# A change to a kernel

A Trainium2 kernel in raw Bass. Each change is traced through the code before it is run; then its result is given, and at the end why.

## The inputs

From the reference program:

~~~python
D_MODEL = 1024
BATCH = 1
SEQ = 512
DEPTH = 1
CHUNK = 64
HEAD_DIM = 64
N_HEADS_FOX = 8
N_HEADS_CHUNK = 8
WIDTH_FOX = N_HEADS_FOX * HEAD_DIM
WIDTH_CHUNK = N_HEADS_CHUNK * HEAD_DIM
LEFT_CHUNKS = 8
BAND_CHUNKS = LEFT_CHUNKS + 1
REL_CLIP = 128
Q_BLOCK = 128
D_FF = 2816
CONV_WIDTH = 3
LN_EPS = 1e-5
N_MOD = 6
PROJ_SIZES = (WIDTH_FOX, WIDTH_FOX, WIDTH_FOX, N_HEADS_FOX,
              WIDTH_CHUNK, WIDTH_CHUNK, WIDTH_CHUNK, D_MODEL, D_MODEL)
PROJ_COLS = sum(PROJ_SIZES)
N_META = 16
EPS = 1e-6
ATT_HEADS = 8
ATT_KV_HEADS = 2
ATT_HEAD_DIM = 64
WINDOW = 128
WINDOW_CHUNKS = WINDOW // CHUNK
GLA_HEADS = 4
GLA_DK = 64
GLA_DV = 128
GLA_GATE_RANK = 16
GLA_GATE_TEMP = 16.0
ATT_Q = ATT_HEADS * ATT_HEAD_DIM
ATT_KV = ATT_KV_HEADS * ATT_HEAD_DIM
GLA_QK = GLA_HEADS * GLA_DK
GLA_V = GLA_HEADS * GLA_DV
SPLITS = (ATT_Q, ATT_KV, ATT_KV, GLA_QK, GLA_QK, GLA_V, GLA_V, GLA_GATE_RANK, D_MODEL, D_MODEL)
_drawn_inputs = setup_inputs
def setup_inputs(seed=0):
    out = dict(first_inputs(seed))
    for name, value in second_inputs(seed + 1).items():
        if name != "x":
            out[name + "_2"] = value
    return out
def setup_inputs(seed=0):
    import zlib
    import numpy as np
    out = dict(_drawn_inputs(seed))
    spreads = {}
    factors = {'rel_bias': 4.532,
     'conv_b': 8.0,
     'b_ada': 5.327,
     'ln1_b': 4.207,
     'ln2_b': 4.463,
     'ffn1_norm_2': 5.965,
     'mix_norm_2': 4.459,
     'gla_gate_b_2': 4.647,
     'gla_out_norm_2': 23.419,
     'att_sinks_2': 64.0,
     'ffn2_norm_2': 21.76}
    for name, (base, spread) in spreads.items():
        noise = np.random.default_rng([zlib.crc32(name.encode()), seed]).standard_normal(out[name].shape)
        drawn = base * np.exp(spread * noise) if base else spread * noise
        out[name] = __import__('jax').numpy.asarray(drawn.astype(out[name].dtype))
    for name, factor in factors.items():
        out[name] = (out[name] * factor).astype(out[name].dtype)
    return out
~~~

## The kernel

This version passes the check below. Parts that the changes do not touch are left out, as marked.

~~~python
from contextlib import ExitStack
import concourse.bass as bass
from concourse import mybir
FP32 = mybir.dt.float32
F32R = mybir.dt.float32r
BF16 = mybir.dt.bfloat16
ACT = mybir.ActivationFunctionType
ALU = mybir.AluOpType
AX = mybir.AxisListType
P = 128
D = 1024
KT = D // P
SEQ = 512
META = 16
TOK = SEQ + META
HALF = TOK // 2
NB = SEQ // P
HEAD = 64
HEADS = 8
CHUNK = 64
D_FF = 2816
FT = D_FF // P
FH = FT // 2
# ... lines 24 to 33 left out
LN_EPS = 1e-5
RMS_EPS = 1e-6
NEG = -1e30
WC = KT * 2 * P
# ... lines 38 to 51 left out
FRONT = [("Q", 0, 2), ("K", 0, 4), ("V", 0, 0), ("Q", 1, 3), ("K", 1, 5), ("V", 1, 1),
# ... lines 53 to 55 left out
LAG = 2
# ... lines 57 to 60 left out
BACK = [("low", 0, 0), ("Q", 0, 72), ("Q", 1, 73), ("KV", 0, 74), ("gq", 0, 75), ("gk", 0, 76), ("gv", 0, 77),
        ("gv", 1, 78), ("gr", 0, 79), ("gr", 1, 80), ("gate", 0, 81), ("gate", 1, 84), ("gate", 2, 87), ("gate", 3, 90)]
BATCH_OF = [0, 1, 2, 3, 5, 7, 9, 11, 13, 14, 15, 16, 17, 18]
# ... lines 64 to 80 left out
def slot_of(n, woven=WOVEN):
    done = 0
# ... lines 83 to 89 left out
        self.c, self.at, self.words, self.held, self.n = chunk, array_index, words, held, n_batches
def plan():
    stages, c, held, seen = {}, 0, [0, 0], {}
    for name, words, nb in STAGES:
# ... lines 94 to 100 left out
class At:
    def __init__(self, base, step=0, i=0):
        self.base, self.step, self.i = base, step, i
    def __add__(self, k):
        return At(self.base + k, self.step, self.i)
    @property
    def n(self):
        return self.step * self.i + self.base if self.step else self.base
    @property
    def half(self):
        return (self.step // 2) * self.i + self.base // 2 if self.step else self.base // 2
    @property
    def odd(self):
        return self.base % 2
def build_program(nc, wts, wfg, wlow, wdown, wada, cond, vecs, xT, metaT, gate_w, band_rel, cf, cb, cw, cs, out):
    st, words = plan()
    n_chunks = len(words)
    with ExitStack() as ctx:
        def sb(name, shape, dt, scope=ctx):
            return scope.enter_context(nc.sbuf_tensor(name, shape, dt))
        sems = {}
        def sem(name):
            if name not in sems:
                sems[name] = ctx.enter_context(nc.semaphore(name))
            return sems[name]
        W_raw = sb("W_raw", [P, 2, WC], FP32)
        W_hi = sb("W_hi", [P, 2, WC], F32R)
        W_lo = sb("W_lo", [P, 2, WC], F32R)
# ... lines 129 to 131 left out
        X = sb("X", [P, KT, TOK], FP32)
        H_hi = sb("H_hi", [P, KT, TOK], F32R)
        with ExitStack() as over:
            SQ = sb("SQ", [P, KT, TOK], FP32, over)
        H_lo = sb("H_lo", [P, KT, TOK], F32R)
        T = sb("T", [P, 3 * 2 * TOK], FP32)
        V = sb("V", [P, VEC_COLS], FP32)
        CF = sb("CF", [P, 3 * P], FP32)
        mod = sb("mod", [P, ADA], FP32)
        mod1 = sb("mod1", [P, ADA], FP32)
        inv_d = sb("inv_d", [P, P], FP32)
        eps_ln = sb("eps_ln", [P, 1], FP32)
# ... lines 144 to 151 left out
        BAND = T[:, 0:2 * D].rearrange("p (h c) -> p h c", h=HEADS)
# ... lines 153 to 156 left out
        ident, exch, tri = CF[:, 0:P], CF[:, P:2 * P], CF[:, 2 * P:3 * P]
# ... lines 158 to 160 left out
        with ExitStack() as over:
            N1 = sb("N1", [P, KT, TOK], FP32, over)
            N2 = sb("N2", [P, KT, TOK], FP32, over)
# ... lines 164 to 187 left out
        with ExitStack() as over:
            sb("ring_below", [P, 2 * (4 * 2 * SEQ + NB * 4 * P) + 3 * SEQ + ADA_PAIR * SEQ], FP32, over)
            ring_0 = sb("ring_0", [P, D], FP32, over)
            sb("ring_between", [P, ADA_PAIR * SEQ], FP32, over)
            ring_1 = sb("ring_1", [P, D], FP32, over)
            A_ring = (ring_0, ring_1)
        with ExitStack() as over:
# ... lines 195 to 200 stand in the diff
            GB = sb("GB", [P, KT, SEQ], FP32, over)
            KL = sb("KL", [P, NB + 1, 2 * P], FP32, over)
            S = sb("S", [P, 2, GLA_CHUNKS, P], FP32, over)
            AM = sb("AM", [P, 2, NB, P], FP32, over)
            LE = sb("LE", [P, 2, TOK], FP32, over)
            LL = sb("LL", [P, 2, TOK], FP32, over)
            LV = sb("LV", [P, NB + 1, SEQ], FP32, over)
            GR = sb("GR", [P, GLA_HEADS, SEQ], FP32, over)
# ... lines 209 to 229 left out
        PS = ctx.enter_context(nc.psum_tensor("PS", [P, 8, 512], FP32))
        w_loaded = [sem("w_loaded0"), sem("w_loaded1")]
        w_hi, w_lo = sem("w_hi"), sem("w_lo")
        w_used = sem("w_used")
        psum_free = [sem("psum_free0"), sem("psum_free1")]
        def vec(name, k=0, n=1):
            return V[:, bass.ds(k + VEC_AT[name], n)]
        def free_at(s, b):
            return psum_free[b.odd], b.half + s.held[b.odd]
        def pview(b, m, tok):
            bank = 4 * b.odd + 2 * m
            return PS[:, bank:bank + 1, :] if tok == SEQ else PS[:, bank:bank + 2, 0:HALF]
# ... lines 242 to 271 left out
        def rows_of(half):
            return slice(HEAD * half, HEAD * half + HEAD)
        def front_bank(k, m):
            return 2 * (k % 2) + m
        def back_bank(b, m):
            return 2 * (b % 2) + m
        def back_halves(b):
            return PS[:, back_bank(b, 0):back_bank(b, 0) + 2, 0:HALF]
# ... lines 280 to 285 stand in the diff
                self.gain, self.bias, self.to, self.src_ready = gain, bias, to, src_ready
            def sem(self, what):
                return sem(f"{self.family}_{what}")
            @property
# ... lines 290 to 295 stand in the diff
                    return self.sums if self.to == "late" else 0
                if (what == "scaled" and self.to in ("N", "late")) or (what == "rounded" and self.to not in ("H", "late")):
                    return 0
                return KT if what in ("centred", "squared", "scaled", "rounded", "done") else 1
            def reach(self, what, value):
                return self.sem(what), value + sum(m.count(what) for m in norms[:self.number] if m.family == self.family)
            def src(self, k):
                return X[:, k, self.at:self.at + self.tok]
            def centred(self, k):
                return N1[:, k, 0:self.tok] if self.center and self.number else self.src(k)
# ... lines 306 to 318 left out
        def modv1(name):
            return lambda k: mod1[:, MODCOL[name] + k:MODCOL[name] + k + 1]
# ... lines 321 to 332 left out
        LN_IN, LN_1, LN_MID, LN_2, RMS_1, RMS_MIX, RMS_2, RMS_OUT = norms
        def wait_src(eng, n, k):
            if n.src_ready is None:
                eng.wait_ge(sem(f"x_loaded{k // 4}"), 16)
            elif isinstance(n.src_ready, int):
                eng.wait_ge(*norms[n.src_ready].reach("done", k + 1))
            else:
                eng.wait_ge(sem("residual"), RESIDUAL[n.src_ready] + k + 1)
        def kv_at(m, n):
            bank = 4 + 2 * m + (n - 1) % 2
            col = 3 if n == 0 else (n - 1) // 2
# ... lines 344 to 356 left out
            return A_low[:, t, :] if t < ADA_LOW else A_high[:, t - ADA_LOW, :]
        def first_mod(tile, s0, g):
            return tile[:, 0:ADA_FIRST].rearrange("p (s k) -> p s k", s=2)[:, s0:2, 4 * g:4 * g + 4]
        def retire(ins, s, b):
            return ins.then_inc(psum_free[b.odd], 1)
# ... lines 362 to 369 stand in the diff
            with eng.Fori(0, n - 1) as i:
                round_of(i, 2, s.words[0])
            round_of(n - 1, 2, after)
        def walk(eng, split, s, n, per, body, after_first=None, ahead=False):
            end = s.c + n * per
            after = words[end] if end < n_chunks else 0
            def chunks_of_round(i, step, size_after, skip=False):
                for k in range(per):
                    nxt = At(s.c + k + 1, step, i)
                    size = s.words[0] if k < per - 1 else size_after
# ... lines 380 to 401 left out
        def _(sp):
            def load(src, c):
# ... lines 404 to 406 left out
                sp.dma_start(W_raw[:, c.odd, 0:n], src).then_inc(w_loaded[c.odd], 16)
# ... lines 408 to 479 left out
        def _(pe):
            def mm(*a, **kw):
                return nc.tensor.matmul(*a, **kw)
            def chunk_ready(c):
                pe.wait_ge(w_lo, (c + 1).n)
            def group_free(s, b):
                sm, v = free_at(s, b)
                if not (isinstance(v, int) and v == 0):
                    pe.wait_ge(sm, v)
            def tile_ready(ready, k):
                if ready is not None:
                    pe.wait_ge(*ready(k))
            def normed(n):
                return lambda k: n.reach("done", k + 1)
            def merged(name):
                return lambda k: (sem("merged_lo"), MERGED[name] + k // 2 + 2 + (name == "merge2"))
            def feature_tile(outs, slot, off, stride, ks, act_hi, act_lo, start=True, stop=True, ready=None):
                for n, k in enumerate(ks):
                    tile_ready(ready, k)
                    a = off + n * stride
                    wh, wl = W_hi[:, slot, a:a + P], W_lo[:, slot, a:a + P]
# ... lines 501 to 505 left out
            def token_tile(o, tok0, slot, off, stride, n_cols, ready=None):
                for k in range(KT):
                    tile_ready(ready, k)
                    a = off + k * stride
                    wh, wl = W_hi[:, slot, a:a + n_cols], W_lo[:, slot, a:a + n_cols]
# ... lines 511 to 517 left out
            def project(s, c, b, tok, at, act_hi=H_hi, act_lo=H_lo, tiles=2, ready=None, within_first=None,
                        before_second=None):
                chunk_ready(c)
                group_free(s, b)
                if ready is not None:
                    for k in range(KT):
                        tile_ready(ready, k)
                        for m in range(tiles):
                            a = (k * tiles + m) * P
                            wh, wl = W_hi[:, c.odd, a:a + P], W_lo[:, c.odd, a:a + P]
                            for n, (w, x) in enumerate(((wh, act_hi), (wh, act_lo), (wl, act_hi))):
                                for o, (t0, tn) in outs_of(b, m, tok, at):
                                    last = mm(o, w, x[:, k, t0:t0 + tn], start=k == 0 and n == 0, stop=k == KT - 1 and n == 2)
                    last.then_inc(w_used, 1)
                    return
                for m in range(tiles):
                    if m == 1 and before_second is not None:
                        before_second()
                    if m == 0 and within_first is not None:
                        n = 6 if tok == TOK else 2
                        feature_tile(outs_of(b, m, tok, at), c.odd, 0, tiles * P, range(n), act_hi, act_lo, stop=False)
                        within_first()
                        feature_tile(outs_of(b, m, tok, at), c.odd, n * tiles * P, tiles * P, range(n, KT), act_hi, act_lo, start=False)
                        continue
                    last = feature_tile(outs_of(b, m, tok, at), c.odd, m * P, tiles * P, range(KT), act_hi, act_lo)
                last.then_inc(w_used, 1)
# ... lines 544 to 549 left out
            def norm(n, after):
                for g in range(2):
                    if after[g]:
                        pe.wait_ge(psum_free[g], after[g])
                if n.center:
                    statistic(n, 4, n.src, lambda k: wait_src(pe, n, k), n.sem("mean"))
                statistic(n, 6, lambda k: SQ[:, k, 0:n.tok], lambda k: pe.wait_ge(*n.reach("squared", k + 1)), n.sem("variance"))
            def front_scores(t):
# ... lines 558 to 569 left out
                for o, n, _, _, _, _ in pair:
                    if fox:
                        last = mm(o[:, i * P:w], ident_b, causal_b, start=False, stop=True, skip_group_check=True)
                    else:
                        h = n - HEADS
                        bias = BAND[:, h, P:2 * P] if i == 0 else BAND[:, h, :]
# ... lines 576 to 617 left out
            def front_project(s, k, ready=None):
# ... lines 619 to 621 left out
                if FRONT[k][0] == "V":
                    for blk in range(NB):
                        o = PS[:, front_bank(k, blk // 2), blk % 2 * 256:blk % 2 * 256 + 256]
                        tok0 = META + blk * P
                        for kt in range(KT):
                            wh, wl = (w[:, c.odd, kt * 2 * P:(kt + 1) * 2 * P] for w in (W_hi, W_lo))
                            xh, xl = H_hi[:, kt, tok0:tok0 + P], H_lo[:, kt, tok0:tok0 + P]
# ... lines 629 to 632 left out
                else:
                    for m in range(2):
                        for kt in range(KT):
# ... lines 636 to 638 left out
                            wh, wl = W_hi[:, c.odd, a:a + P], W_lo[:, c.odd, a:a + P]
                            xh, xl = H_hi[:, kt, META:TOK], H_lo[:, kt, META:TOK]
# ... lines 641 to 645 left out
            def first_projections():
                def tile(k, kt):
                    for m in range(2):
                        a = kt * 2 * P + m * P
                        wh, wl = W_hi[:, k, a:a + P], W_lo[:, k, a:a + P]
                        xh, xl = H_hi[:, kt, META:TOK], H_lo[:, kt, META:TOK]
                        for n, (w, x) in enumerate(((wh, xh), (wh, xl), (wl, xh))):
                            last = mm(PS[:, front_bank(k, m), :], w, x, start=kt == 0 and n == 0, stop=kt == KT - 1 and n == 2)
                    return last
                chunk_ready(At(0))
                for kt in range(KT + LAG):
                    if kt < KT:
                        tile_ready(normed(LN_IN), kt)
                        last = tile(0, kt)
                        if kt == KT - 1:
                            last.then_inc(w_used, 1)
# ... lines 662 to 665 left out
                last.then_inc(w_used, 1)
            def win_scores(t):
# ... lines 668 to 675 left out
                for o, _, h, _, _, _ in pair:
# ... lines 677 to 679 left out
                    else:
                        if i >= 2:
                            mm(o[:, prev:prev + P], slope, CW[:, 0:P], start=False, stop=True, skip_group_check=True)
                        last = mm(o[:, own:own + P], slope, CW[:, P:2 * P], start=False, stop=True, skip_group_check=True)
                    last.then_inc(sem("att_scores"), 1)
            def win_output(phase):
                for half in range(2):
                    o = PS[:, PVOUT, half * 2 * P:(half + 1) * 2 * P]
                    for m, part in enumerate((PTM_hi, PTM_lo)):
                        mm(o, VW[0:META, NB, half, :], part[:, half, :], start=m == 0, stop=False)
                    values = win_values(phase)
                    for n, (j, at, to, w) in enumerate(values):
                        for m, part in enumerate((PTW_hi, PTW_lo)):
# ... lines 693 to 698 stand in the diff
                for o, (t0, tn) in n.outs(n.late_bank):
                    last = mm(o, inv_d[:, :], total[:, 0, t0:t0 + tn], start=True, stop=True)
                last.then_inc(n.sem("variance"), 1)
            def win_steps():
                for t in range(WIN_STEPS):
                    v = t - 3
                    if t == 1:
                        pe.wait_ge(sem("att_v"), 1)
                        for n in range(NB):
                            nc.tensor.transpose(PS[:, PVOUT, n * P:(n + 1) * P], VT[:, META + n * P:META + (n + 1) * P], ident)
# ... lines 709 to 711 left out
                        nc.tensor.transpose(PS[0:META, TURNED, 0:P], VT[:, 0:META], ident).then_inc(sem("att_v_turned"), 1)
# ... lines 713 to 749 left out
            def gla_states(s):
                pe.wait_ge(sem("kl_ready"), 1)
                pe.wait_ge(*free_at(s, At(14)))
                for m in range(2):
                    for n in (0, 1, 3, 5, 7, 2, 4, 6):
                        blk, r = (NB, slice(0, META)) if n == 0 else ((n - 1) // 2, rows_of((n - 1) % 2))
# ... lines 756 to 771 left out
            def gla_out(m):
                bank = 6 - 2 * m
# ... lines 774 to 822 left out
            def back_tokens(s, k, b, blocks, off, n_cols, out_of):
# ... lines 824 to 826 left out
                for blk in blocks:
                    tok0 = META + blk * P if blk < NB else 0
                    for kt in range(KT):
                        a = kt * 2 * P + off
                        wh, wl = W_hi[:, c.odd, a:a + n_cols], W_lo[:, c.odd, a:a + n_cols]
                        xh, xl = H_hi[:, kt, tok0:tok0 + P], H_lo[:, kt, tok0:tok0 + P]
# ... lines 833 to 838 left out
            def back_features(s, k, b, w_of, ready=None):
                group_free(s, At(b))
                for kt in range(KT):
                    tile_ready(ready, kt)
                    wh, wl = w_of(kt)
# ... lines 844 to 849 left out
            def back_project(s, k, ready=None):
                what, g, _ = BACK[k]
# ... lines 852 to 869 left out
                elif what == "gv":
                    bank = back_bank(b, 0)
# ... lines 872 to 876 left out
                else:
                    group_free(s, At(b))
                    for m in range(2):
                        for kt in range(KT):
                            wh, wl = weights(m * P, 2 * P)(kt)
                            xh, xl = H_hi[:, kt, META:TOK], H_lo[:, kt, META:TOK]
# ... lines 883 to 936 left out
            def project_all(name, n, tok, at, act_hi=H_hi, act_lo=H_lo, ready=None):
                s = st[name]
                if ready is not None:
                    for k in range(2):
                        project(s, At(s.c + k), At(k), tok, at, act_hi, act_lo, ready=ready if k == 0 else None)
                with pe.Fori(0 if ready is None else 1, n) as i:
                    for k in range(2):
                        project(s, At(s.c + k, 2, i), At(k, 2, i), tok, at, act_hi, act_lo)
            def down(name, tok, held):
                s = st[name]
                with pe.Fori(0, KT // 2) as i:
                    for b2 in range(2):
                        b = At(b2, 2, i)
                        for half in range(2):
# ... lines 951 to 954 left out
                            pe.wait_ge(sem("hidden_lo"), held + ((FH - 1) // 2 + 1 if half == 0 else FH))
                            ks = range(FH * half, FH * half + FH)
                            feature_tile(outs_of(b, 0, tok, 0), c.odd, 0, P, ks, G_hi, G_lo,
                                         start=half == 0, stop=half == 1).then_inc(w_used, 1)
# ... lines 959 to 962 left out
            for half in range(2):
                c = At(s.c + half)
                chunk_ready(c)
                last = feature_tile([(score_bank(1), (META, SEQ))], c.odd, 0, P, range(4 * half, 4 * half + 4),
                                    H_hi, H_lo, start=half == 0, stop=half == 1)
                last.then_inc(w_used, 1)
# ... lines 969 to 974 left out
            for t, _ in enumerate(front_steps()):
                for _ in range(WOVEN[t]):
                    next(dense, None)
            for _ in dense:
                pass
            s = st["merge1"]
            pe.wait_ge(psum_free[0], s.held[0])
# ... lines 982 to 991 stand in the diff
            down("down2", TOK, HIDDEN["up2"])
            back(st["back"])
            s = st["merge2"]
            pe.wait_ge(psum_free[0], s.held[0])
            pe.wait_ge(psum_free[1], s.held[1])
# ... lines 997 to 1000 left out
            project_all("out2", 2, SEQ, 0, M2_hi, M2_lo, ready=merged("merge2"))
# ... lines 1002 to 1005 left out
        def _(act):
            def activate(*a, **kw):
                return nc.scalar.activation(*a, **kw)
            def split(c, size):
                act.wait_ge(w_loaded[c.odd], (c.half + 1) * 16)
                if not (c.step == 0 and c.base < 2):
                    act.wait_ge(w_used, (c + -1).n)
                activate(W_hi[:, c.odd, 0:size], W_raw[:, c.odd, 0:size], ACT.Copy).then_inc(w_hi, 1)
            def used(c):
                act.wait_ge(w_used, (c + 1).n)
            def late_tile(n, k):
# ... lines 1017 to 1019 left out
                activate(H_hi[:, k, n.at:n.at + n.tok], n.src(k), ACT.Copy, scale=n.gain(k)).then_inc(n.sem("rounded"), 1)
            def late_squares(n, ks):
                for k in ks:
                    wait_src(act, n, k)
                    activate(N1[:, k, 0:n.tok], n.src(k), ACT.Square).then_inc(n.sem("squared"), 1)
            def square_of(k):
                n = RMS_MIX
                wait_src(act, n, k)
                if k == 0:
                    act.wait_ge(sem("hidden_prod"), HIDDEN["up2"] + FH + 1)
                if k >= 4:
                    act.wait_ge(*n.reach("added", k - 3))
                activate(square_tile(k), n.src(k), ACT.Square).then_inc(n.sem("squared"), 1)
# ... lines 1033 to 1035 left out
                         ).then_inc(n.sem("deviation"), 1)
            def norm(n, between=lambda: None, before_root=lambda: None, after_tile=lambda k: None):
# ... lines 1038 to 1040 left out
                        activate(SQ[:, k, 0:n.tok], n.centred(k), ACT.Square).then_inc(n.sem("squared"), 1)
# ... lines 1042 to 1046 left out
                        activate(SQ[:, k, 0:n.tok], n.src(k), ACT.Square).then_inc(n.sem("squared"), 1)
# ... lines 1048 to 1050 left out
                         ).then_inc(n.sem("deviation"), 1)
# ... lines 1052 to 1061 left out
                    ins.then_inc(n.sem("rounded" if n.to == "H" else "done"), 1)
# ... lines 1063 to 1101 left out
            def front_out(s, k):
                what, g, _ = FRONT[k]
                used(At(chunk_of(k)))
                src = PS[:, front_bank(k, 0):front_bank(k, 0) + 2, :]
# ... lines 1106 to 1291 left out
            def up_first(name):
                s = st[name]
                def body(i, step, k):
                    c, b = At(s.c + k, step, i), At(k, step, i)
                    if k == 1:
                        act.wait_ge(psum_free[0], i + (s.held[0] + 1))
# ... lines 1298 to 1301 left out
                    for m in range(2):
                        col = i * 2 + (k * FT + m)
                        activate((TA, TB)[k][:, m, 0:SEQ], PS[:, 4 * b.odd + 2 * m, :], ACT.Identity,
                                 bias=vec("conv_b", col), scale=vec("conv_w", col + 2 * 2 * FT)
# ... lines 1306 to 1310 left out
            def up_second(name, tok, n, squares_left):
                s = st[name]
                def root():
                    late_squares(n, squares_left)
                    split(At(s.c + 2), WC)
                    late_root(n)
                def body(i, step, k):
                    if k == 0:
                        act.wait_ge(psum_free[0], i + (s.held[0] + 1))
                        activate(TA[:, :, 0:tok], TA[:, :, 0:tok], ACT.Silu).then_inc(sem("hidden_silu"), 1)
                    else:
# ... lines 1322 to 1327 stand in the diff
                    if k == 0:
                        if name == "out1":
                            act.wait_ge(sem("x_again"), 16)
                        activate(X[:, bass.ds(i * (KT // n), KT // n), META:TOK], X[:, bass.ds(i * (KT // n), KT // n), META:TOK],
                                 ACT.Copy, scale=ALPHA).then_inc(sem(f"{name}_alpha"), 1)
                walk(act, split, s, n, per, body, ahead=name == "down1")
            def only_split(name, n, per):
                walk(act, split, st[name], n, per, lambda i, step, k: None)
# ... lines 1336 to 1356 left out
            activate(F[:, 1, :], F[:, 1, :], ACT.Ln, bias=one[0:HEADS, :]).then_inc(sem("gate_log"), 1)
            split(At(5), words[5])
            act.wait_ge(sem("fox_scan"), 1)
            for at in (0, HEAD):
                ins = activate(F2[at:at + HEADS, :], F[:, 2, :], ACT.Copy)
            ins.then_inc(sem("fox_decay_hi"), 1)
            weave(front_steps(), front_dense(s))
            act.wait_ge(sem("ada_used"), ADA)
# ... lines 1365 to 1372 stand in the diff
            up_second("up2", TOK, RMS_1, range(KT))
            s = st["down2"]
            for f in range(KT):
                for half in range(2):
                    split(At(s.c + 2 * f + half + 1), words[s.c + 2 * f + half + 1])
# ... lines 1378 to 1381 left out
            split(At(st["back"].c + 1), WC)
# ... lines 1383 to 1396 left out
        def _(dve):
            vector = nc.vector
            def split(c, size):
                dve.wait_ge(w_hi, (c + 1).n)
                vector.tensor_tensor(W_lo[:, c.odd, 0:size], W_raw[:, c.odd, 0:size],
                                     W_hi[:, c.odd, 0:size].bitcast(FP32), ALU.subtract).then_inc(w_lo, 1)
            def used(c):
                dve.wait_ge(w_used, (c + 1).n)
            def late_tile(n, k):
                dve.wait_ge(*n.reach("rounded", k + 1))
                vector.scalar_tensor_tensor(out=H_lo[:, k, n.at:n.at + n.tok], in0=n.src(k), scalar=n.gain(k),
                                            in1=H_hi[:, k, n.at:n.at + n.tok].bitcast(FP32), op0=ALU.mult, op1=ALU.subtract
                                            ).then_inc(n.sem("done"), 1)
            def late_root(n, between=lambda: None):
                for step, (to, by, w) in enumerate(((0, 2, 2), (4, 6, 2), (0, 4, 2), (0, 1, 1))):
                    dve.wait_ge(*n.reach("squared", KT // 2 if step == 0 else KT))
# ... lines 1413 to 1441 left out
                ins.then_inc(n.sem("done"), 1)
            def norm(n, between=lambda: None, before_scale=lambda: None, after_tile=lambda k: None):
                if n.center:
                    dve.wait_ge(*n.reach("mean", 1))
                    for k in range(KT):
                        vector.tensor_tensor(halves(n.centred(k), n.tok), halves(n.src(k), n.tok), n.spread(4),
                                             ALU.subtract).then_inc(n.sem("centred"), 1)
                between()
                dve.wait_ge(*n.reach("deviation", 1))
                vector.reciprocal(INV[:, 0:n.tok], DEV[:, 0:n.tok]).then_inc(n.sem("inverse"), 1)
                before_scale()
                dve.wait_ge(*n.reach("inverse", 1))
                for k in range(KT):
                    vector.scalar_tensor_tensor(out=N2[:, k, 0:n.tok], in0=n.centred(k), scalar=n.gain(k),
                                                in1=INV[:, 0:n.tok], op0=ALU.mult, op1=ALU.mult
                                                ).then_inc(n.sem("done" if n.to == "N" else "scaled"), 1)
                    if n.to == "H" and k:
                        leave(n, k - 1)
                    if k >= 3:
                        after_tile(k - 3)
                for k in range(KT - 3, KT):
                    after_tile(k)
                if n.to == "H":
                    leave(n, KT - 1)
# ... lines 1466 to 1502 left out
            def front_rest(s, k):
                what, g, _ = FRONT[k]
# ... lines 1505 to 1507 left out
                src = PS[:, front_bank(k, 0):front_bank(k, 0) + 2, :]
# ... lines 1509 to 1758 left out
            def scaled_gate(s, k):
                what, g, _ = BACK[k]
                dst, done = (GR, "gr_raw") if what == "gr" else (GB, "gate_kept")
# ... lines 1762 to 1782 left out
            def merge_one(name, m_hi, m_lo):
                s = st[name]
                dve.sem_inc(sem("merged_lo"), 1)
                def body(i, step, k):
# ... lines 1787 to 1799 left out
                    else:
                        dve.wait_ge(psum_free[1 - b.odd], (At(k - 1, step, i).half + s.held[1 - b.odd]) + 1)
# ... lines 1802 to 1807 left out
                    dve.wait_ge(psum_free[b.odd], (b.half + s.held[b.odd]) + 1)
# ... lines 1809 to 1815 left out
            def residual_sum(name, tiles_per_batch, gain, tok, at):
                s = st[name]
                n, per = (2, 2) if tiles_per_batch == 2 else (4, 4)
                def body(i, step, k):
                    if tiles_per_batch == 1 and k % 2 == 0:
                        return
                    b = At(k if tiles_per_batch == 2 else k // 2, 2, i)
                    used(At(s.c + k, step, i))
                    if gain is not None and gain != 0.5 and (k == 0 or (tiles_per_batch == 1 and k == 1)):
                        dve.wait_ge(sem(f"{name}_alpha"), i + 1)
                    for m in range(tiles_per_batch):
                        f = (i * (n_tiles_per_round)) + (m + tiles_per_batch * b.base)
                        x = X[:, bass.ds(f, 1), at:at + tok].rearrange("p o t -> p (o t)")
                        ps = pview(b, m, tok)
                        if gain is None:
                            ins = vector.tensor_tensor(halves(x, tok), ps, halves(x, tok), ALU.add)
                        else:
                            g = 0.5 if gain == 0.5 else mod1[:, bass.ds(f + MODCOL[gain], 1)]
                            ins = vector.scalar_tensor_tensor(out=halves(x, tok), in0=ps, scalar=g, in1=halves(x, tok),
                                                              op0=ALU.mult, op1=ALU.add)
                        ins.then_inc(sem("residual"), 1)
                    dve.wait_ge(sem("residual"), (i * n_tiles_per_round) + (RESIDUAL[name] + tiles_per_batch * (b.base + 1)))
# ... lines 1838 to 1843 stand in the diff
                def body(i, step, k):
                    b = At(k, step, i)
                    tile = (TA, TB)[k]
                    for tap in (1, 2):
                        for m in range(2):
# ... lines 1849 to 1859 left out
                    if k == 1:
                        dve.wait_ge(psum_free[1], i + (s.held[1] + 1))
# ... lines 1862 to 1870 left out
            def up_second(name, tok, n):
                s = st[name]
                def body(i, step, k):
# ... lines 1874 to 1879 left out
                    if k == 1:
                        dve.wait_ge(psum_free[1], i + (s.held[1] + 1))
# ... lines 1882 to 1913 left out
                    vector.tensor_tensor(n.src(k), n.src(k), PS[:, 4, :], ALU.subtract).then_inc(n.sem("centred"), 1)
# ... lines 1915 to 1928 left out
                                                op0=ALU.mult, op1=ALU.mult).then_inc(n.sem("scaled"), 1)
# ... lines 1930 to 1933 left out
            def modulation(c0, c1, done):
                dve.wait_ge(sem("ada_used"), c1)
                vector.tensor_tensor(mod[:, c0:c1], mod[:, c0:c1], vec("b_ada", c0, c1 - c0), ALU.add
                                     ).then_inc(sem(done + "_sum"), 1)
                dve.wait_ge(sem(done + "_sum"), 1)
                vector.tensor_scalar(mod1[:, c0:c1], mod[:, c0:c1], 1.0, None, ALU.add).then_inc(sem(done), 1)
# ... lines 1940 to 1943 left out
            vector.memset(inv_d[:, :], 1.0 / D).then_inc(sem("consts"), 1)
# ... lines 1945 to 1960 left out
            vector.tensor_tensor(F[:, 0, :], F[:, 0, :], F[:, 1, :], ALU.subtract).then_inc(sem("gate_logsig"), 1)
            dve.wait_ge(sem("gate_logsig"), 1)
            vector.tensor_tensor_scan(F[:, 2, :], one[0:HEADS, :].to_broadcast([HEADS, SEQ]), F[:, 0, :], 0.0,
                                      ALU.mult, ALU.subtract).then_inc(sem("fox_scan"), 1)
            split(At(5), words[5])
            dve.wait_ge(sem("fox_decay_hi"), 1)
            for at in (0, HEAD):
                vector.tensor_tensor(F2[at + 32:at + 32 + HEADS, :], F[:, 2, :], F2[0:HEADS, :].bitcast(FP32), ALU.subtract
                                     ).then_inc(sem("fox_decay"), 1)
            take_ada(ADA_FIRST + 4, ADA_WOVEN)
# ... lines 1971 to 1979 stand in the diff
            norm(LN_2, after_tile=lambda k: late_tile(RMS_1, k))
            up_second("up2", TOK, RMS_1)
            s = st["down2"]
            for f in range(KT):
                b = At(f)
                for half in range(2):
                    split(At(s.c + 2 * f + half + 1), words[s.c + 2 * f + half + 1])
                used(At(s.c + 2 * f + 1))
                x = halves(X[:, f, :], TOK)
                vector.scalar_tensor_tensor(out=x, in0=pview(b, 0, TOK), scalar=0.5, in1=x, op0=ALU.mult, op1=ALU.add
                                            ).then_inc(sem("residual"), 1)
                dve.wait_ge(sem("residual"), RESIDUAL["down2"] + f + 1)
                dve.sem_inc(psum_free[f % 2], 1)
# ... lines 1993 to 2000 left out
            for k in range(4):
                split(At(s.c + k + 1), words[s.c + k + 1])
                used(At(s.c + k))
                for t in (2 * k, 2 * k + 1):
                    x = X[:, t, META:TOK]
                    vector.tensor_tensor(x, PS[:, 4 * (k % 2) + 2 * (t % 2), :], x, ALU.add).then_inc(sem("residual"), 1)
                dve.wait_ge(sem("residual"), RESIDUAL["out2"] + 2 * k + 2)
                dve.sem_inc(psum_free[k % 2], 1)
# ... lines 2009 to 2013 left out
def kernel(**inputs):
# ... lines 2015 to 2028 left out
    def merge_chunks(gate_one, gate_two, one, two):
        g1, g2, b = chunked(gate_one), chunked(gate_two), chunked(np.concatenate([one, two]))
# ... lines 2031 to 2036 left out
    (aq, ak, av, gq, gk, gv, gr, low, ga2, gb2) = np.split(w2, np.cumsum([512, 128, 128, 256, 256, 512, 512, RANK, D]), axis=1)
# ... lines 2038 to 2055 left out
    ident = np.eye(P, dtype=np.float32)
# ... lines 2057 to 2062 left out
    reach = (kpos // CHUNK <= qpos // CHUNK) & (kpos // CHUNK >= qpos // CHUNK - 2)
# ... lines 2064 to 2098 left out
~~~

## The check

Each version is built for the chip and then run in the instruction-level simulator with its race detector on. The run must end, and the outputs must be finite and agree with the reference within bounds. A version can fail by a data race, a semaphore race, a deadlock, NaN or inf, wrong values, a read of memory that it has not written, or a refusal by the build. The simulator fills memory that was never written with NaN and refuses most reads of bytes that still belong to an earlier tile.

## Change 1, to the kernel above

~~~diff
--- before.py
+++ after.py
@@ -195,6 +195,12 @@
             GA = sb("GA", [P, KT, SEQ], FP32, over)
             M_hi = sb("M_hi", [P, KT, SEQ], F32R, over)
             M_lo = sb("M_lo", [P, KT, SEQ], F32R, over)
+            sb("pair_below", [P, 8 * P], FP32, over)
+            SW = sb("SW", [P, KT, 2, 32], FP32, over)
+            ST = sb("ST", [HEAD, SEQ], FP32, over)
+            BC = sb("BC", [P, 2, KT], FP32, over)
+            BS = sb("BS", [P, 4], FP32, over)
+            SC = sb("SC", [P, 9, NB], FP32, over)
         with ExitStack() as over:
             O2G_hi = sb("O2G_hi", [P, 4, SEQ], F32R, over)
             O2G_lo = sb("O2G_lo", [P, 4, SEQ], F32R, over)
@@ -280,6 +286,11 @@
         def score_bank(t):
             return PS[:, 4 + t % 2, :]
         TURNED, PVOUT = 6, 7
+        PAIR_COUNTS = ({"mean": 1, "centred": KT, "squared": KT, "variance": 1, "deviation": 2, "scaled": KT, "done": KT},
+                       {"scaled": KT, "rounded": KT, "done": KT})
+        C_MEAN, C_SQUARE, C_SPREAD, C_DEV1, C_INV1, C_SHIFT, C_VAR2, C_DEV2, C_INV2 = range(9)
+        def turned(j):
+            return PS[:, 5, 0:NB * HEAD].rearrange("p (b c) -> p b c", c=HEAD)[:, :, j]
         class Norm:
             def __init__(self, number, at, tok, center, gain, bias, to, src_ready):
                 self.number, self.at, self.tok, self.center = number, at, tok, center
@@ -290,6 +301,8 @@
             def family(self):
                 return "late" if self.to == "late" else "norm"
             def count(self, what):
+                if self.number in (1, 2):
+                    return PAIR_COUNTS[self.number - 1].get(what, 0)
                 if what in ("mean", "centred") and not self.center:
                     return 0
                 if what == "added":
@@ -362,8 +375,8 @@
         def walk_ahead(eng, split, s, n, body, tail):
             after = words[s.c + 2 * n]
             def round_of(i, step, size):
+                split(At(s.c + 2, step, i), size)
                 body(i, step, 0)
-                split(At(s.c + 2, step, i), size)
                 body(i, step, 1)
                 split(At(s.c + 3, step, i), size)
                 tail(i)
@@ -693,6 +706,56 @@
                             last = mm(o[:, to:to + w], VW[:, j, half, :], part[:, half, at:at + w],
                                       start=False, stop=n == len(values) - 1 and m == 1)
                 last.then_inc(sem("att_pv"), 1)
+            def pair_sums():
+                pe.wait_ge(sem("presummed"), 5)
+                mm(PS[:, 1, :], inv_d[:, :], N1[:, KT - 2, 0:SEQ], start=True, stop=False)
+                for k in (KT - 2, KT - 1):
+                    wait_src(pe, LN_1, k)
+                    last = mm(PS[:, 1, :], inv_d[:, :], LN_1.src(k), start=False, stop=k == KT - 1)
+                last.then_inc(LN_1.sem("mean"), 1)
+                pe.wait_ge(sem("pair_set"), 8)
+                for k in range(KT):
+                    pe.wait_ge(*LN_1.reach("centred", k + 1))
+                    mm(PS[0:32, 3, :], SW[:, k, 0, :], N1[:, k, 0:SEQ], start=k == 0, stop=k == KT - 1)
+                    pe.wait_ge(*LN_1.reach("squared", k + 1))
+                    last = mm(PS[32:64, 3, :], SW[:, k, 1, :], SQ[:, k, 0:SEQ], start=k == 0, stop=k == KT - 1, skip_group_check=True)
+                last.then_inc(LN_1.sem("variance"), 1)
+                pe.wait_ge(sem("pair_rows"), 1)
+                for blk in range(NB):
+                    last = nc.tensor.transpose(PS[:, 5, blk * HEAD:(blk + 1) * HEAD], ST[:, blk * P:(blk + 1) * P], ident[0:HEAD, 0:HEAD])
+                last.then_inc(sem("pair_turned"), 1)
+                for bank, col, ready in ((7, C_INV1, 4), (1, C_SHIFT, 5), (3, C_INV2, 9)):
+                    pe.wait_ge(sem("pair_column"), ready)
+                    for blk in range(NB):
+                        last = mm(PS[:, bank, blk * P:(blk + 1) * P], SC[:, col, blk:blk + 1].to_broadcast([P, P]), ident,
+                                  start=True, stop=True)
+                    last.then_inc(sem("pair_spread"), 1)
+            def pair_up():
+                s = st["up1"]
+                def tile(k, kt):
+                    c, b = At(s.c + k), At(k)
+                    for m in range(2):
+                        a = kt * 2 * P + m * P
+                        wh, wl = W_hi[:, c.odd, a:a + P], W_lo[:, c.odd, a:a + P]
+                        xh, xl = H_hi[:, kt, META:TOK], H_lo[:, kt, META:TOK]
+                        for n, (w, x) in enumerate(((wh, xh), (wh, xl), (wl, xh))):
+                            last = mm(PS[:, 4 * b.odd + 2 * m, :], w, x, start=kt == 0 and n == 0, stop=kt == KT - 1 and n == 2)
+                    return last
+                for k in range(2):
+                    chunk_ready(At(s.c + k))
+                    group_free(s, At(k))
+                for kt in range(KT + LAG):
+                    if kt < KT:
+                        tile_ready(normed(LN_MID), kt)
+                        last = tile(0, kt)
+                        if kt == KT - 1:
+                            last.then_inc(w_used, 1)
+                    if kt >= LAG:
+                        last = tile(1, kt - LAG)
+                last.then_inc(w_used, 1)
+                with pe.Fori(1, FH) as i:
+                    for k in range(2):
+                        project(s, At(s.c + k, 2, i), At(k, 2, i), SEQ, META)
             def late_root(n):
                 pe.wait_ge(*n.reach("added", n.sums))
                 total = TA if n is RMS_MIX else N1
@@ -982,10 +1045,14 @@
             pe.wait_ge(psum_free[1], s.held[1])
             pe.wait_ge(sem("f_olo"), HEADS)
             merge_one("merge1", [(O_hi[:, 4 * br:4 * br + 4, :], O_lo[:, 4 * br:4 * br + 4, :]) for br in range(2)])
-            project_all("out1", 2, SEQ, 0, M_hi, M_lo, ready=merged("merge1"))
-            norm(LN_1, st["up1"].held)
-            norm(LN_MID, st["up1"].held)
-            project_all("up1", FH, SEQ, META, ready=normed(LN_MID))
+            s = st["out1"]
+            for k in range(4):
+                project(s, At(s.c + k), At(k), SEQ, 0, M_hi, M_lo, ready=merged("merge1") if k == 0 else None)
+                if k < 2:
+                    pe.wait_ge(sem("pair_set"), 1 + 6 * k)
+                    mm(PS[:, 5, k:k + 1], inv_d[:, :], BS[:, k:k + 1], start=True, stop=True).then_inc(sem("pair_bias"), 1)
+            pair_sums()
+            pair_up()
             down("down1", SEQ, HIDDEN["up1"])
             norm(LN_2, st["up2"].held)
             project_late("up2", FH, RMS_1, TOK, 0)
@@ -1322,6 +1389,20 @@
                         act.wait_ge(sem("hidden_prod"), i + (HIDDEN[name] + 2))
                         activate(G_hi[:, bass.ds(i * 2, 2), 0:tok], TC[:, :, 0:tok], ACT.Copy).then_inc(sem("hidden_hi"), 1)
                 walk(act, split, s, FH, 2, body, root)
+            def pair_norm():
+                one_, two = LN_1, LN_MID
+                for k in range(KT):
+                    act.wait_ge(*one_.reach("centred", k + 1))
+                    activate(SQ[:, k, 0:SEQ], N1[:, k, 0:SEQ], ACT.Square).then_inc(one_.sem("squared"), 1)
+                act.wait_ge(sem("pair_turned"), 1)
+                activate(SC[:, C_DEV1, :], turned(32), ACT.Sqrt, bias=eps_ln[:, :]).then_inc(one_.sem("deviation"), 1)
+                act.wait_ge(sem("pair_column"), 8)
+                activate(SC[:, C_DEV2, :], SC[:, C_VAR2, :], ACT.Sqrt, bias=BS[:, 3:4]).then_inc(one_.sem("deviation"), 1)
+                for k in range(KT):
+                    act.wait_ge(*one_.reach("scaled", k + 1))
+                    activate(one_.src(k), N2[:, k, 0:SEQ], ACT.Identity, bias=one_.bias(k)).then_inc(one_.sem("done"), 1)
+                    act.wait_ge(*two.reach("scaled", k + 1))
+                    activate(H_hi[:, k, META:TOK], N1[:, k, 0:SEQ], ACT.Identity, bias=two.bias(k)).then_inc(two.sem("rounded"), 1)
             def scale_residual(name, n, per):
                 s = st[name]
                 def body(i, step, k):
@@ -1365,8 +1446,7 @@
             merge_one("merge1", GA, M_hi)
             scale_residual("out1", 2, 2)
             split(At(st["up1"].c + 1), WC)
-            norm(LN_1)
-            norm(LN_MID)
+            pair_norm()
             up_first("up1")
             scale_residual("down1", 4, 4)
             norm(LN_2, after_tile=lambda k: late_tile(RMS_1, k))
@@ -1838,6 +1918,98 @@
                     dve.sem_inc(psum_free[b.odd], 1)
                 n_tiles_per_round = 2 * tiles_per_batch
                 walk(dve, split, s, n, per, body, ahead=name == "down1")
+            def set_done(ins, n):
+                ins.then_inc(sem("pair_set"), 1)
+                dve.wait_ge(sem("pair_set"), n)
+            def pair_set_first():
+                set_done(vector.tensor_reduce(BS[:, 0:1], vec("ln1_b", 0, KT), AX.X, ALU.add), 1)
+                vector.memset(SW[:, :, :, :], 0.0).then_inc(sem("pair_zero"), 1)
+                dve.wait_ge(sem("pair_bias"), 1)
+                set_done(vector.tensor_copy(BS[:, 2:3], PS[:, 5, 0:1]), 2)
+                set_done(vector.tensor_scalar(BC[:, 0, :], vec("ln1_b", 0, KT), BS[:, 2:3], None, ALU.subtract), 3)
+                dve.wait_ge(sem("pair_zero"), 1)
+                g = vec("ln1_g", 0, KT)
+                set_done(vector.tensor_scalar(SW[:, :, 0, 0], g, 1.0 / D, None, ALU.mult), 4)
+                vector.memset(SW[:, :, 1, 0], 1.0 / D)
+                vector.scalar_tensor_tensor(out=SW[:, :, 0, 1], in0=BC[:, 0, :], scalar=1.0 / D, in1=g, op0=ALU.mult, op1=ALU.mult)
+                set_done(vector.scalar_tensor_tensor(out=SW[:, :, 1, 1], in0=g, scalar=1.0 / D, in1=g, op0=ALU.mult, op1=ALU.mult), 5)
+                set_done(vector.tensor_tensor(BC[:, 1, :], BC[:, 0, :], BC[:, 0, :], ALU.mult), 6)
+                set_done(vector.tensor_reduce(BS[:, 1:2], BC[:, 1, :], AX.X, ALU.add), 7)
+            def pair_set_second():
+                dve.wait_ge(sem("pair_bias"), 2)
+                set_done(vector.tensor_scalar(BS[:, 3:4], PS[:, 5, 1:2], LN_EPS, None, ALU.add), 8)
+            def pair_residual():
+                s = st["out1"]
+                n = LN_1
+                total = N1[:, KT - 2, 0:SEQ]
+                for k in range(4):
+                    split(At(s.c + k + 1), words[s.c + k + 1])
+                    if k == 0:
+                        pair_set_first()
+                    if k == 2:
+                        pair_set_second()
+                    used(At(s.c + k))
+                    dve.wait_ge(sem("out1_alpha"), k // 2 + 1)
+                    for m in range(2):
+                        f = 2 * k + m
+                        vector.scalar_tensor_tensor(out=n.src(f), in0=pview(At(k), m, SEQ)[:, 0, :], scalar=modv1("g1")(f),
+                                                    in1=n.src(f), op0=ALU.mult, op1=ALU.add).then_inc(sem("residual"), 1)
+                    dve.wait_ge(sem("residual"), 2 * k + 2)
+                    dve.sem_inc(psum_free[k % 2], 1)
+                    if k == 0:
+                        vector.tensor_tensor(total, n.src(0), n.src(1), ALU.add).then_inc(sem("presummed"), 1)
+                    elif k < 3:
+                        for f in (2 * k, 2 * k + 1):
+                            dve.wait_ge(sem("presummed"), f - 1)
+                            vector.tensor_tensor(total, total, n.src(f), ALU.add).then_inc(sem("presummed"), 1)
+            def pair_norm():
+                one_, two = LN_1, LN_MID
+                dve.wait_ge(*one_.reach("mean", 1))
+                for k in range(KT):
+                    vector.tensor_tensor(N1[:, k, 0:SEQ], one_.src(k), PS[:, 1, :], ALU.subtract).then_inc(one_.sem("centred"), 1)
+                split(At(st["up1"].c + 1), WC)
+                dve.wait_ge(*one_.reach("variance", 1))
+                vector.tensor_copy(ST[:, :], PS[0:HEAD, 3, :]).then_inc(sem("pair_rows"), 1)
+                dve.wait_ge(sem("pair_turned"), 1)
+                def column(ins, n):
+                    ins.then_inc(sem("pair_column"), 1)
+                    dve.wait_ge(sem("pair_column"), n)
+                def c(i):
+                    return SC[:, i, :]
+                column(vector.tensor_copy(c(C_MEAN), turned(0)), 1)
+                column(vector.tensor_tensor(c(C_SQUARE), c(C_MEAN), c(C_MEAN), ALU.mult), 2)
+                column(vector.tensor_tensor(c(C_SPREAD), turned(33), c(C_SQUARE), ALU.subtract), 3)
+                dve.wait_ge(*one_.reach("deviation", 1))
+                column(vector.reciprocal(c(C_INV1), c(C_DEV1)), 4)
+                column(vector.tensor_tensor(c(C_SHIFT), c(C_INV1), c(C_MEAN), ALU.mult), 5)
+                column(vector.tensor_tensor(c(C_SQUARE), c(C_SPREAD), c(C_INV1), ALU.mult), 6)
+                column(vector.scalar_tensor_tensor(out=c(C_SPREAD), in0=turned(1), scalar=2.0, in1=c(C_SQUARE), op0=ALU.mult, op1=ALU.add), 7)
+                column(vector.tensor_tensor(c(C_VAR2), c(C_SPREAD), c(C_INV1), ALU.mult), 8)
+                dve.wait_ge(*one_.reach("deviation", 2))
+                vector.reciprocal(c(C_INV2), c(C_DEV2)).then_inc(sem("pair_column"), 1)
+                def low(k):
+                    dve.wait_ge(*two.reach("rounded", k + 1))
+                    vector.scalar_tensor_tensor(out=H_lo[:, k, META:TOK], in0=N1[:, k, 0:SEQ], scalar=two.bias(k),
+                                                in1=H_hi[:, k, META:TOK].bitcast(FP32), op0=ALU.add, op1=ALU.subtract
+                                                ).then_inc(two.sem("done"), 1)
+                for k in range(KT):
+                    if k == 0:
+                        dve.wait_ge(sem("pair_spread"), 1)
+                    vector.scalar_tensor_tensor(out=N2[:, k, 0:SEQ], in0=N1[:, k, 0:SEQ], scalar=one_.gain(k), in1=PS[:, 7, :],
+                                                op0=ALU.mult, op1=ALU.mult).then_inc(one_.sem("scaled"), 1)
+                    if k == 0:
+                        dve.wait_ge(sem("pair_spread"), 2)
+                    if k:
+                        low(k - 1)
+                    dve.wait_ge(*one_.reach("scaled", k + 1))
+                    vector.scalar_tensor_tensor(out=N1[:, k, 0:SEQ], in0=N2[:, k, 0:SEQ], scalar=BC[:, 0, k:k + 1], in1=PS[:, 1, :],
+                                                op0=ALU.add, op1=ALU.subtract).then_inc(sem("shifted"), 1)
+                    if k == 0:
+                        dve.wait_ge(sem("pair_spread"), 3)
+                    dve.wait_ge(sem("shifted"), k + 1)
+                    vector.scalar_tensor_tensor(out=N1[:, k, 0:SEQ], in0=N1[:, k, 0:SEQ], scalar=two.gain(k), in1=PS[:, 3, :],
+                                                op0=ALU.mult, op1=ALU.mult).then_inc(two.sem("scaled"), 1)
+                low(KT - 1)
             def up_first(name):
                 s = st[name]
                 dve.sem_inc(sem("hidden_prod"), 1)
@@ -1971,9 +2143,8 @@
             weave(front_steps(), front_dense(s))
             dve.wait_ge(sem("mod_rest"), 1)
             merge_one("merge1", M_hi, M_lo)
-            residual_sum("out1", 2, "g1", SEQ, META)
-            norm(LN_1, between=lambda: split(At(st["up1"].c + 1), WC))
-            norm(LN_MID)
+            pair_residual()
+            pair_norm()
             dve.wait_ge(sem("merged_lo"), 5)
             up_first("up1")
             residual_sum("down1", 1, "g2", SEQ, META)
~~~

### Trace

1. Hunks in the diff's order:
 - The `GA`/`M_hi`/`M_lo` overlay gains `pair_below` (4096 B), `SW` (2048 B), `ST` (2048 B), `BC`, `BS`, `SC`.
 - `PAIR_COUNTS`, the `C_*` columns and `turned(j)` (a view of bank 5) are new.
 - `Norm.count` returns `PAIR_COUNTS` for norms 1 and 2.
 - `walk_ahead` puts the split of chunk `s.c + 2` before `body(i, step, 0)`.
 - PE gains `pair_sums` (banks 1, 3, 5, 7) and `pair_up`; its main line drops `norm(LN_1)`, `norm(LN_MID)` and two `project_all` calls.
 - Act gains `pair_norm` in place of two norms.
 - DVE gains `pair_set_first`, `pair_set_second`, `pair_residual` and `pair_norm` in place of `residual_sum("out1")` and two norms.
 - New semaphores: `pair_set`, `pair_zero`, `pair_bias`, `presummed`, `pair_rows`, `pair_turned`, `pair_column`, `pair_spread`, `shifted`. The norm semaphores are reused.

2. Overlay. If it starts where `N1` does, `N1[:, 6, 0:SEQ]` (`total`) covers bytes 12672 to 14720, inside `GA` (0 to 16384) and clear of `M_hi`. PE still reads `M_hi` and `M_lo` for out1 chunks 2 and 3 when `total` is written. Does this hurt? `total` comes after `used(At(s.c + 0))`, and chunk 0's matmuls waited for the merged tiles, so the merge is over. The bases between overlays are in left-out lines, so the exact aliases of `SW` to `SC` cannot be formed. No printed line shows a live owner there.

3. `pair_set`. Counts: 1 for `BS[0]`, 2 and 3 after `pair_bias` 1, 4, 5, 6, 7, then 8 at k = 2 after `pair_bias` 2. PE waits `1 + 6 * k`, which is 1 and then 7, then 8 in `pair_sums`. PE's first bias matmul follows project 0, whose chunk was split earlier; project 1 needs chunk `s.c + 1`, which DVE splits before `pair_set_first`. No cycle here. `SW` columns are written after `pair_zero`, so the zeroes do not overtake them. All 64 rows of bank 3 are written, since `SW` has 32 columns per half, so `ST` copies written data.

4. `presummed`. k = 0 gives 1; k = 1 has f = 2, 3 waiting for 1, 2; k = 2 has f = 4, 5 waiting for 3, 4. Final value 5, which PE awaits. PE then adds tiles 6 and 7 by itself. The mean covers eight tiles.

5. Algebra. Rows 0, 1, 32 and 33 are mean(g·n), mean(bc·g·n), mean(n²) and mean(g²n²). The second variance is (inv1·(r33 − r0²) + 2·r1)·inv1 plus mean(bc²) + eps through `BS[:, 3:4]`. That is the variance of g·n·inv1 + b. It closes.

6. PSUM. Bank 3 takes two accumulation groups, on partitions 0–31 and 32–63. The Trainium skill's PSUM page says the written-bits are cleared per bank and 32-partition quadrant, so each group's start leaves the other alone. Bank 1 is rewritten for the shift after `pair_column` 5, later than DVE's centring reads. Bank 3 is rewritten after `pair_column` 9, later than `pair_rows`.
 One doubt stays: Act's `Sqrt` of `turned(32)` and DVE's copy of `turned(0)` both start from `pair_turned` 1 and read bank 5. The same page says ScalarE and VectorE reads of one bank and quadrant can collide on the chip. They are two reads, with no write between them, so this is a possibility only.

7. `walk_ahead`. Act's split of chunk `s.c + 2` waits for `w_used` at `s.c + 1`, which is chunk `s.c` used, and that chunk's matmuls need nothing from the body now placed later. The split order c + 2, c + 3 is kept on Act and DVE alike. No cycle.

8. The columns. DVE counts 1, 2, 3, waits for deviation 1 from Act, then 4 to 8. Act waits for 8 and raises deviation 2, and DVE writes `C_INV2`, raising 9. PE awaits 4, 5 and 9. This completes, with `pair_spread` reaching 3.

9. The interleaved tile loop. Which semaphores do `one_` and `two` use? `sem(self, what)` returns `f"{self.family}_{what}"`, and `family` is "late" only for `to == "late"`, else "norm". Act gives `LN_1` a bias pass and `LN_MID` feeds `H`; the removed lines ran both through `norm`, not `late_root`, so both are family "norm". Both therefore raise `norm_scaled`.
 `reach` adds the counts of the earlier norms of that family. Let B be the value before `LN_1`. Then `one_.reach("scaled", k + 1)` is B + k + 1, and `two.reach("scaled", k + 1)` is B + 8 + k + 1, because `PAIR_COUNTS[0]["scaled"]` is KT = 8.
 These thresholds assume that all eight `LN_1` tiles precede the first `LN_MID` tile.

10. DVE trips.
 - k = 0: N2 tile 0 gives B + 1; it waits `one_` at B + 1, does the shift, waits `shifted` 1, then the last product raises `norm_scaled` to B + 2.
 - k = 1: N2 tile 1 gives B + 3. Then `low(0)` runs `dve.wait_ge(*two.reach("rounded", 1))`.

 Act trips.
 - k = 0: waits B + 1, writes `one_.src(0)`, raises `done`. Then `act.wait_ge(*two.reach("scaled", 1))` needs B + 9.

 Only DVE raises `norm_scaled`, and it stands at B + 3, stopped inside `low(0)`. The `rounded` increment it needs is Act's `activate(H_hi[:, 0, ...])`, which comes after the B + 9 wait. `PAIR_COUNTS[0]` has no "rounded" entry, so that base adds nothing from `LN_1`; the wait is for the first new `rounded` increment.
 Can anything else move it? PE is in `pair_up`, waiting for `LN_MID` done, and raises neither. Act and DVE wait on each other for ever. A middle trip (k = 4) and the last are not reached.

11. Would the shared semaphore be met first as a race? Act's wait for B + 1 is met only by the N2 tile 0 increment, and `done` has only Act's single new increment when everything stops. The later waits, `one_` at B + 2 among them, are never executed by Act. DVE's own wait at k = 1 for B + 2 stands behind `low(0)`. The race in `norm_done` between Act and DVE increments likewise lies beyond the stop.

12. Operands elsewhere. Each DVE instruction has at most one PSUM tensor input (`turned(1)` with an SBUF `C_SQUARE`, bank 7 with `N1`). The transposes of `ST` use `ident[0:64, 0:64]` and write 64 columns of fp32. `SC` broadcast as the stationary operand is a step of 0 along the free dimension. Nothing here is plainly refused.

13. Weighing. The stop in step 10 happens on every schedule, at tile 0 of `LN_MID`: Act needs B + 9 while DVE can give only B + 3. The bank 5 read pair of step 6 comes earlier in time but is two reads, possible rather than certain as a fault. The forecast is that the run ends in a deadlock between the Act and DVE engines.

Verdict before the run: it deadlocks (chance of passing: 3 in 100).

### Result

The version failed with a data race.

~~~text
PsumBankConflict: PSUM bank conflict (core 0): Activation READ(PS) and the earlier DVE READ(PS) both use PSUM bank 5, partitions 0-31, and nothing orders them: the earlier instruction is DVE instruction #493 and engine Activation is only synchronized with DVE instructions through #492.
Prior Instruction I-9235 : DVE TensorCopy wait:S[pair_turned]>=1 out=[dt.float32@SC_set:[[36, 128], [1, 4]]] in=[dt.float32@PS_set+2560:[[4096, 128], [64, 4]]]  update:S[pair_column]++1
Current Instruction I-7178 : ACT Activation wait:S[pair_turned]>=1 out=[dt.float32@SC_set+12:[[36, 128], [1, 4]]] in=[dt.float32@PS_set+2592:[[4096, 128], [64, 4]], dt.float32@eps_ln_set:[[1, 128], [1, 1]], 1, 0] func=ActivationFunctionType.Sqrt  update:S[norm_deviation]++1
~~~

## Trying a fix

Step 6 found the read pair: Act's `Sqrt` of `turned(32)` (I-7178), DVE's `turned(0)` copy (#493, I-9235), bank 5, after `pair_turned` 1. The `turned(33)` read is the same slip. Act must wait for column 3; step 10's deadlock needs interleaved thresholds and `norm_done` without `LN_1`.

~~~diff
--- before.py
+++ after.py
@@ -287,5 +287,5 @@
             return PS[:, 4 + t % 2, :]
         TURNED, PVOUT = 6, 7
-        PAIR_COUNTS = ({"mean": 1, "centred": KT, "squared": KT, "variance": 1, "deviation": 2, "scaled": KT, "done": KT},
+        PAIR_COUNTS = ({"mean": 1, "centred": KT, "squared": KT, "variance": 1, "deviation": 2, "scaled": KT},
                        {"scaled": KT, "rounded": KT, "done": KT})
         C_MEAN, C_SQUARE, C_SPREAD, C_DEV1, C_INV1, C_SHIFT, C_VAR2, C_DEV2, C_INV2 = range(9)
@@ -1396,11 +1396,12 @@
                     activate(SQ[:, k, 0:SEQ], N1[:, k, 0:SEQ], ACT.Square).then_inc(one_.sem("squared"), 1)
                 act.wait_ge(sem("pair_turned"), 1)
+                act.wait_ge(sem("pair_column"), 3)
                 activate(SC[:, C_DEV1, :], turned(32), ACT.Sqrt, bias=eps_ln[:, :]).then_inc(one_.sem("deviation"), 1)
                 act.wait_ge(sem("pair_column"), 8)
                 activate(SC[:, C_DEV2, :], SC[:, C_VAR2, :], ACT.Sqrt, bias=BS[:, 3:4]).then_inc(one_.sem("deviation"), 1)
                 for k in range(KT):
-                    act.wait_ge(*one_.reach("scaled", k + 1))
-                    activate(one_.src(k), N2[:, k, 0:SEQ], ACT.Identity, bias=one_.bias(k)).then_inc(one_.sem("done"), 1)
-                    act.wait_ge(*two.reach("scaled", k + 1))
+                    act.wait_ge(*one_.reach("scaled", 2 * k + 1))
+                    activate(one_.src(k), N2[:, k, 0:SEQ], ACT.Identity, bias=one_.bias(k))
+                    act.wait_ge(*one_.reach("scaled", 2 * k + 2))
                     activate(H_hi[:, k, META:TOK], N1[:, k, 0:SEQ], ACT.Identity, bias=two.bias(k)).then_inc(two.sem("rounded"), 1)
             def scale_residual(name, n, per):
@@ -2002,5 +2003,5 @@
                     if k:
                         low(k - 1)
-                    dve.wait_ge(*one_.reach("scaled", k + 1))
+                    dve.wait_ge(*one_.reach("scaled", 2 * k + 1))
                     vector.scalar_tensor_tensor(out=N1[:, k, 0:SEQ], in0=N2[:, k, 0:SEQ], scalar=BC[:, 0, k:k + 1], in1=PS[:, 1, :],
                                                 op0=ALU.add, op1=ALU.subtract).then_inc(sem("shifted"), 1)
~~~

Act's `Sqrt` now follows DVE's bank 5 reads for columns 1 and 3, and `turned(1)` follows deviation 1. Columns 1 to 3 need nothing from Act. The `norm_scaled` waits match the alternating increments, 16 in all, and only DVE raises `norm_done` for `LN_MID`. No semaphore is added. The risks are a left-out wait for `LN_1` done, Act's X writes being covered only by the later `rounded` increments, and faults beyond the old stop. Passing is likely. Chance of passing: 77 in 100.

The patched version passed the check.

The run confirms the patch as a whole; the patched version was not run on a chip. It cures the conflict: Act's `Sqrt` follows both of DVE's earlier bank 5 reads, and `turned(1)` follows deviation 1. The overlap of the `Sqrt` with DVE's first three columns is given up. The `norm_scaled` thresholds and the dropped `done` count were not tested alone, so the run does not prove that each was needed. The sentence before the patch ties the dropped `done` count to step 10's deadlock. That is wrong: the cycle of step 10 is in the `norm_scaled` thresholds alone, and the dropped count answers the mixing of `norm_done` increments in step 11.

## Why change 1 failed

The deciding rule is in the message and on the Trainium skill's PSUM page: two engines may not use one bank and 32-partition quadrant together, reads against reads included. Before the change, DVE's printed `norm` centred its tiles, waited for deviation 1 and then took the reciprocal of `DEV`; it read no PSUM row of the variance.

The second fault, which the run did not reach, is a wait cycle: on a count shared by two interleaved series, a threshold cannot be met if it counts increments that the raising engine makes only after the waiter's own next signal.

A chip is exposed to the read pair too: the page measures ScalarE reads colliding with VectorE reads, with an error and wrong data. Whether these four-element reads would overlap is not run.

The trace in hindsight. Step 6 went wrong. It found the exact pair and even recalled that such reads can collide. It then set the pair aside as "two reads, with no write between them", as if a fault needed a write. The page it cited says otherwise. The two identical waits in the code leave the reads unordered on every schedule, so step 13's "possible rather than certain as a fault" is false too. Both reads come before the tile loop, so this fault is met first, and the forecast of steps 10 and 13 that the run ends in a deadlock is wrong.

The counts of steps 9 and 10 hold against the code, but no run reached that deadlock. The patched version lacks it: Act waits at `2 * k + 1` and `2 * k + 2` on one count, and DVE at `2 * k + 1`. It also takes `LN_1` out of `norm_done`, which removes the mixing of increments that step 11 named.

To carry over. When a change lets ScalarE and VectorE both read a PSUM bank after one producer's increment, look for an ordering between the two readers themselves, since read against read in one bank and quadrant counts as a conflict. Rank it by where it falls in the program, ahead of any later deadlock.
